# A change to a kernel

A Trainium2 kernel in Tile. Each change is traced through the code before it is run; then its result is given, and at the end why.

## The inputs

From the reference program:

~~~python
D_MODEL = 1024
BATCH = 1
SEQ = 1024
DEPTH = 2
DEC_BATCH = 8
DEC_SEQ = 1
PAST_LEN = 4096
PAGE_SIZE = 128
N_A = DEPTH // 2
N_B = DEPTH - N_A
D_A = D_MODEL
DK_A = 128
H_A = D_A // DK_A
DV_A = D_A // H_A
CHUNK_A = 32
LB_FLOOR = 1e-30
H_B = D_MODEL // 128
NOPE = 128
ROPE_DIM = 64
V_DIM = 128
Q_LORA = 384
KV_LORA = 256
ROPE_THETA = 10000.0
Q_BLOCK = 128
SCALE = (NOPE + ROPE_DIM) ** -0.5
MASK_VALUE = -1e30
D_FF = ((8 * D_MODEL // 3 + 255) // 256) * 256
EPS = 1e-6
kernel_name = 'yoco_hgrn2_mla_decoder_step'
_drawn_inputs = setup_inputs
def setup_inputs(seed: int = 0) -> dict:
    key = jax.random.key(seed)
    ks = jax.random.split(key, 24)
    f32 = jnp.float32
    def nrm(k, shape, fan_in):
        return jax.random.normal(k, shape, f32) * (fan_in ** -0.5)
    def gain(k, shape):
        return 1.0 + 0.05 * jax.random.normal(k, shape, f32)
    n_pages = PAST_LEN // PAGE_SIZE
    n_used = DEC_BATCH * n_pages
    n_pool = n_used + max(1, n_used // 4)
    page_table = jax.random.permutation(ks[5], n_pool)[:n_used].reshape(DEC_BATCH, n_pages).astype(jnp.int32)
    return {
        'x_prompt': jax.random.normal(ks[0], (BATCH, SEQ, D_MODEL), f32),
        'x_sample': jax.random.normal(ks[1], (DEC_BATCH, DEC_SEQ, D_MODEL), f32),
        'state_hgrn': 0.3 * jax.random.normal(ks[2], (N_A, DEC_BATCH, H_A, DK_A, DV_A), f32),
        'cache_kv_latent': jax.random.normal(ks[3], (n_pool, PAGE_SIZE, KV_LORA), f32),
        'cache_k_rope': jax.random.normal(ks[4], (n_pool, PAGE_SIZE, ROPE_DIM), f32),
        'page_table': page_table,
        'norm_gains': gain(ks[6], (DEPTH, 4, D_MODEL)),
        'w_ffn_in': nrm(ks[7], (DEPTH, D_MODEL, 2 * D_FF), D_MODEL),
        'w_ffn_out': nrm(ks[8], (DEPTH, D_FF, D_MODEL), D_FF),
        'w_in_a': nrm(ks[9], (N_A, D_MODEL, 4 * D_A), D_MODEL),
        'lb_logits': 0.5 * jax.random.normal(ks[10], (N_A, D_A), f32),
        'g_norm_a': gain(ks[11], (N_A, D_A)),
        'w_out_a': nrm(ks[12], (N_A, D_A, D_MODEL), D_A),
        'kv_norm': gain(ks[13], (D_MODEL,)),
        'w_dkv': nrm(ks[14], (D_MODEL, KV_LORA + ROPE_DIM), D_MODEL),
        'kv_a_norm': gain(ks[15], (KV_LORA,)),
        'w_ukv': nrm(ks[16], (KV_LORA, H_B * (NOPE + V_DIM)), KV_LORA),
        'w_dq': nrm(ks[17], (N_B, D_MODEL, Q_LORA), D_MODEL),
        'q_a_norm': gain(ks[18], (N_B, Q_LORA)),
        'w_uq': nrm(ks[19], (N_B, Q_LORA, H_B * (NOPE + ROPE_DIM)), Q_LORA),
        'w_out_b': nrm(ks[20], (N_B, H_B * V_DIM, D_MODEL), H_B * V_DIM),
    }
def setup_inputs(seed=0):
    import zlib
    import numpy as np
    out = dict(_drawn_inputs(seed))
    spreads = {}
    factors = {}
    for name, (base, spread) in spreads.items():
        noise = np.random.default_rng([zlib.crc32(name.encode()), seed]).standard_normal(out[name].shape)
        drawn = base * np.exp(spread * noise) if base else spread * noise
        out[name] = jnp.asarray(drawn.astype(out[name].dtype))
    for name, factor in factors.items():
        out[name] = (out[name] * factor).astype(out[name].dtype)
    return out
~~~

## The kernel

This version passes the check below. Parts that the changes do not touch are left out, as marked.

~~~python
import itertools
from contextlib import ExitStack
import concourse.bass as bass
import concourse.tile as tile
from concourse import mybir
from concourse._compat import with_exitstack
F32 = mybir.dt.float32
F32R = mybir.dt.float32r
BF16 = mybir.dt.bfloat16
U8 = mybir.dt.uint8
I32 = mybir.dt.int32
AF = mybir.ActivationFunctionType
ALU = mybir.AluOpType
AX = mybir.AxisListType
P = 128
D = 1024
KC = D // P
SEQ = 1024
NB = 8
# ... lines 20 to 25 stand in the diff
EPS = 1e-6
LAT = 256
ROPE = 64
QL = 384
NPG = 32
PAGE = 128
SCALE = (128 + 64) ** -0.5
class Core:
    def __init__(self, ctx, tc, c):
        self.tc, self.nc, self.ctx = tc, tc.nc, ctx
        nc = self.nc
        tc.keep_in_program_order(nc.scalar.preload_act_table_set("natural_log_exp_and_others"))
        self.const = ctx.enter_context(tc.tile_pool(name="const", bufs=1))
        self.rp = ctx.enter_context(tc.tile_pool(name="rp", bufs=1))
        self.ps = ctx.enter_context(tc.tile_pool(name="ps", bufs=8, space=bass.MemoryType.PSUM))
        self.wp = ctx.enter_context(tc.tile_pool(name="wp", bufs=3))
        self.ident = self.const.tile([P, P], F32, name="ident")
        nc.sync.dma_start(out=self.ident, in_=c["ident"])
        self.one = self.const.tile([P, P], F32, name="one")
        nc.vector.memset(self.one, 1.0)
        self.one32 = self.const.tile([P, P], F32, name="one32")
        nc.vector.memset(self.one32, 1.0 / 32)
        self.eps = self.const.tile([P, 1], F32, name="eps")
        nc.vector.memset(self.eps, EPS)
        self.xpool = None
        self.early, self.ahead = [], {}
        self.accs = None
        self.pre = None
        self.open_x()
    def open_x(self):
        self.xh, self.xl = [None] * NS, [None] * NS
        self.xpool = self.right("xpool")
# ... lines 58 to 72 left out
    def right(self, name, bufs=1):
        st = ExitStack()
        return st, st.enter_context(self.tc.tile_pool(name=name, bufs=bufs, side="right", reuse_waits="tile"))
    def x_tiles(self, pool, spans):
        for s in spans:
            self.xh[s] = pool.tile([P, KC, W], F32R, name=f"xh{s}")
            self.xl[s] = pool.tile([P, KC, W], F32R, name=f"xl{s}")
# ... lines 80 to 84 left out
    def new_acc(self):
        return self.accs[1].tile([P, KC, W], F32, name="acc", tag="acc")
    def psum(self):
        return self.ps.tile([P, 512], F32, name="ps", tag="ps")
    def load_gains(self, rows, among):
# ... lines 90 to 92 left out
        cols = self.const.tile([P, n], F32, name="gains")
# ... lines 94 to 98 left out
        def turn():
            pt = self.psum()
            nc.tensor.transpose(pt[:, :n], nat[:n, :], self.ident[:n, :n])
            nc.vector.tensor_copy(cols, pt[:, :n])
        self.turn_gains = turn
        return cols
    def split(self, hi, lo, src, lo_eng=None):
        self.nc.scalar.copy(hi, src)
        (lo_eng or self.nc.vector).tensor_tensor(out=lo, in0=src, in1=hi, op=ALU.subtract)
    def weight(self, src, a, b, gain=None, pool=None, nb=2, place=None, eng=None):
        if self.early:
            return self.early.pop(0)
        nc = self.nc
        n = a * b
        raw = self.wp.tile([P, 1024], F32, name="raw", tag="raw", bufs=2)
        if place:
            wh, wl = place
        else:
            nb = 3 if pool is None else nb
            pool = pool or self.wp
            w = pool.tile([P, 2, 1024], F32R, name="w", tag="w", bufs=nb)
            wh, wl = w[:, 0], w[:, 1]
        rv = raw[:, :n].rearrange("p (a b) -> p a b", a=a)
        for dst, sp in (src if isinstance(src, list) else [(slice(0, b), src)]):
            nc.sync.dma_start(out=rv[:, :, dst], in_=sp)
        if gain is not None:
            nc.gpsimd.tensor_tensor(out=rv, in0=rv, in1=gain.unsqueeze(2).to_broadcast([P, a, b]), op=ALU.mult)
        nc.scalar.copy(wh[:, :n], raw[:, :n])
        eng = eng or (nc.vector if gain is not None else nc.gpsimd)
        for o in range(0, n, 512):
            sl = slice(o, min(o + 512, n))
            eng.tensor_tensor(out=wl[:, sl], in0=raw[:, sl], in1=wh[:, sl], op=ALU.subtract)
        return (wh[:, :n].rearrange("p (a b) -> p a b", a=a), wl[:, :n].rearrange("p (a b) -> p a b", a=a))
# ... lines 132 to 150 stand in the diff
        if (n, s) in self.ahead:
            return self.ahead.pop((n, s))
        pp = self.psum()[:, :W]
        self.mm3(pp, [((wt[0][:, j, :], wt[1][:, j, :]), self.xterm(j, s)) for j in range(KC)])
        return pp
    def rstd(self, pool, srcs, ones, n, out=None, tags=("rs_m", "rs_y", "rs_q"), exp=False):
        nc = self.nc
        pv = self.psum()[:, :W]
        for i, t in enumerate(srcs):
            nc.tensor.matmul(pv, lhsT=ones, rhs=t, start=i == 0, stop=i == len(srcs) - 1)
        m, y, q = (pool.tile([P, W], F32, name=i, tag=i) for i in tags)
        nc.scalar.activation(out=m, in_=pv, func=AF.Identity, scale=1.0 / n, bias=self.eps)
        if exp:
            nc.scalar.activation(out=y, in_=m, func=AF.Ln)
            nc.scalar.activation(out=y, in_=y, func=AF.Exp, scale=-0.5)
        else:
            nc.scalar.activation(out=y, in_=pv, func=AF.Abs_reciprocal_sqrt, scale=1.0 / n, bias=self.eps)
        nc.scalar.activation(out=q, in_=y, func=AF.Square)
        nc.vector.scalar_tensor_tensor(out=q, in0=q, scalar=-0.5, in1=m, op0=ALU.mult, op1=ALU.mult)
        out = y if out is None else out
        nc.vector.scalar_tensor_tensor(out=out, in0=q, scalar=1.5, in1=y, op0=ALU.add, op1=ALU.mult)
        yield
        return out
    def put_x(self, s, c, y, gain):
        nc = self.nc
        xh, xl = self.xh[s][:, c, :], self.xl[s][:, c, :]
        if gain is None:
            nc.scalar.copy(xh, y)
            nc.vector.tensor_tensor(out=xl, in0=y, in1=xh, op=ALU.subtract)
        else:
            nc.scalar.activation(out=xh, in_=y, func=AF.Copy, scale=gain[:, c:c + 1])
            nc.vector.scalar_tensor_tensor(out=xl, in0=y, scalar=gain[:, c:c + 1], in1=xh, op0=ALU.mult, op1=ALU.subtract)
    def new_r(self, s):
        return self.rp.tile([P, W], F32, name=f"r{s}", tag=f"r{s}")
class Squares:
    def __init__(self, k, pool, tag="sq", bufs=5, rev=0):
        self.rev = rev
        self.k, self.pool, self.tag, self.bufs, self.ready, self.n = k, pool, tag, bufs, [], 0
    def add(self, src, eng=None, place=None):
# ... lines 190 to 196 left out
    def flush(self):
        k = self.k
        while len(self.ready) >= 4:
            if self.n == 0:
                self.ps = k.psum()
            for i in (range(4), (3, 2, 1, 0), (3, 0, 1, 2), (1, 0, 3, 2))[self.rev]:
                k.nc.tensor.matmul(self.ps[32 * i:32 * i + 32, :W], lhsT=k.one[:, :32], rhs=self.ready[i], start=self.n == 0, stop=self.n == KC - 4, tile_position=(0, 32 * i))
            self.n += 4
            self.ready = self.ready[4:]
    def rstd(self, out=None, tags=("rs_m", "rs_y", "rs_q"), exp=False):
        self.flush()
        yield
        t = self.pool.tile([P, W], F32, name=tags[0], tag=tags[0])
        self.k.nc.scalar.copy(t, self.ps[:, :W])
        yield
        return (yield from self.k.rstd(self.pool, [t], self.k.one32, D, out, tags, exp))
def result(gen):
    while True:
        try:
            next(gen)
        except StopIteration as e:
            return e.value
KN = {
    'hgrn': {'first': (3, 1, 2, 3), 'lags': (1, 1), 'fp': 4, 'fs': 4, 'rev1': 0, 'rev2': 0, 'rate': 2, 'rate0': 0},
    'ffn0': {'first': (1, 1, 3, 4), 'lags': (1, 0), 'fp': 5, 'fs': 4, 'rev1': 0, 'rev2': 0, 'rate': 2, 'rate0': 0},
    'mla': {'first': (2, 1, 1, 4), 'lags': (1, 1), 'fp': 3, 'fs': 6, 'rev1': 3, 'rev2': 3, 'rate': 2, 'rate0': 0},
    'fills': (2, 3, 4, 5, 7, 8, 10, 11, 12, 13),
    'early': (8, 1),
    'ev': (0, 0, 1),
    'm1': 2,
    'm2': 3,
    'm3': 4,
    'hm': 2,
    'ho': 1,
    'groups': ((0, 4), (4, 7), (7, 8)),
    'brate': 2,
    'pace': (8, 26, 13),
    'ahead': 3,
# ... lines 235 to 241 stand in the diff
    def products(s):
        sq = Squares(k, pool, rev=kn['rev1'])
        for c in range(KC):
            outf(s, c)
            sq.add(acc[s][:, c:c + 1, :])
            if c == kn['fp']:
                sq.flush()
            yield sq
    def norm(s, sq):
        last = s == NS - 1
        for _ in range(lags[0]):
            yield
        r1 = yield from sq.rstd()
        s2 = Squares(k, pool, rev=kn['rev2'])
# ... lines 256 to 267 stand in the diff
            elif c < 2:
                ss.append(k.rp.tile([P, W], F32, name=f"ss{c}", tag=f"ss{c}"))
                nc.scalar.activation(out=ss[c], in_=y, func=AF.Square)
            else:
                nc.scalar.activation(out=xs, in_=y, func=AF.Square)
# ... lines 273 to 282 stand in the diff
    def catch_up(n):
        while behind and n:
            if next(behind[0], behind) is behind:
                behind.pop(0)
            n -= 1
    for s in range(NS):
# ... lines 289 to 297 stand in the diff
    catch_up(-1)
    return rs
EV = KN['ev']
def load_x(k, x_prompt, x_sample, g_next, x_d, tile_x, tile_y, pool):
    nc = k.nc
    tiles = [(t, o, min(P, W - o)) for t, o in enumerate(range(0, W, P))]
    xs, ys = {}, {}
    def fetch(s):
        xs[s] = []
        for t, o, n in tiles:
            t0 = s * W + o
            m = min(n, SEQ - t0)
            if s == 0:
                xt = k.x0[t]
            else:
                xt = tile_x()
                nc.sync.dma_start(out=xt[:m, :], in_=x_prompt[0, t0:t0 + m, :])
            if m < n:
                nc.sync.dma_start(out=xt[m:n, :], in_=x_sample[:, 0, :])
            xs[s].append(xt)
    def turn(s):
        y = ys[s] = tile_y()
        for t, o, n in tiles:
            for hf in range(2):
                pt = k.psum()
                for j in range(4):
                    c = 4 * hf + j
                    nc.tensor.transpose(pt[:, j * n:(j + 1) * n], xs[s][t][:n, c * P:(c + 1) * P], k.ident[:n, :n])
                pv = pt[:, :4 * n].rearrange("p (j n) -> p j n", j=4)
                (nc.scalar.copy if hf and EV[s] else nc.vector.tensor_copy)(y[:, 4 * hf:4 * hf + 4, o:o + n], pv)
# ... lines 328 to 368 left out
def finish_out(k, pool, outf, acc, g_post, x_d, y_prompt, y_sample):
    nc = k.nc
    tiles = [(t, o, min(P, W - o)) for t, o in enumerate(range(0, W, P))]
# ... lines 372 to 374 left out
    places = ("xh0", "xl0", "xh1")
    ys, sums, turned = {}, {}, {}
    def turn(s, c):
        i = next(i for i, (lo, hi) in enumerate(groups) if lo <= c < hi)
        lo, hi = groups[i]
# ... lines 380 to 383 left out
        for t, o, n in tiles:
# ... lines 385 to 387 left out
            if c == hi - 1:
                src, cols = turned[t][:n, :(hi - lo) * P], slice(lo * P, hi * P)
# ... lines 390 to 392 left out
    def close(s, xs):
# ... lines 394 to 398 left out
        nc.scalar.activation(out=y, in_=v, func=AF.Abs_reciprocal_sqrt, scale=1.0 / D, bias=k.eps)
        nc.vector.tensor_tensor(out=q, in0=y, in1=y, op=ALU.mult)
        nc.vector.scalar_tensor_tensor(out=q, in0=q, scalar=-0.5, in1=m, op0=ALU.mult, op1=ALU.mult)
        nc.vector.scalar_tensor_tensor(out=y, in0=q, scalar=1.5, in1=y, op0=ALU.add, op1=ALU.mult)
        for t, o, n in tiles:
            yt = ys[s][t][:n]
            for hf in range(2):
                yield
                pt = k.psum()
                for j in range(4):
                    nc.tensor.transpose(pt[:n, j * P:(j + 1) * P], xs[:, 4 * hf + j, o:o + n], k.ident)
                cols = slice(512 * hf, 512 * hf + 512)
                nc.vector.scalar_tensor_tensor(out=yt[:, cols], in0=yt[:, cols], scalar=y[:n, t:t + 1], in1=pt[:n, :], op0=ALU.mult, op1=ALU.add)
# ... lines 412 to 417 left out
    for s in range(NS):
        for c in range(KC):
            outf(s, c)
            if c == 0:
                xs = k.xpool[1].tile([P, KC, W], F32, name="xs", tag=places[s])
                nc.sync.dma_start(out=xs, in_=x_d[s])
            for _ in range(KN['brate'] if c and behind is not None else 0):
                next(behind, None)
            if c:
                turn(s, c - 1)
        for _ in behind or ():
            pass
# ... lines 430 to 489 stand in the diff
def out_chunk(k, wt, G, fs, s, dc):
    po = k.psum()[:, :W]
    ds = slice(dc * P, (dc + 1) * P)
    k.mm3(po, [((wt[f][0][:, 0, ds], wt[f][1][:, 0, ds]), G[f, s]) for f in fs])
    return po
class OutProj:
    def __init__(self, k, w_out, o_dram):
        self.k, self.w_out, self.o_dram, self.wt = k, w_out, o_dram, {}
        self.low, self.acc, self.kept = None, None, None
    def weight(self, f, pool=None, place=None):
        self.wt[f] = self.k.weight(self.w_out[f * P:(f + 1) * P, :].unsqueeze(1), 1, D, None, pool, H - 3 if self.low is None else 1, place, self.k.nc.vector if pool is not None else None)
    def load(self, s, hs):
        k = self.k
        for i, x in enumerate((k.xh, k.xl)):
            k.nc.sync.dma_start(out=x[s][:, hs, :].bitcast(F32), in_=self.o_dram[hs, i, :, s * W:(s + 1) * W].rearrange("h p t -> p h t"))
    def part(self, f, dc):
        return tuple(w[:, 0, dc * P:(dc + 1) * P] for w in self.wt[f])
    def first(self, n, heads=H - 1):
        k = self.k
        self.partial, self.loaded = n, heads
        self.load(0, slice(0, heads))
        k.xpool2[0].close()
        self.kept, pool = k.right("kept")
        self.sums = [pool.tile([P, KC, W], F32, name="sums")]
        yield from self.add_up(0, n, lambda f: k.xterm(f, 0))
    def first2(self, n):
        k = self.k
        self.partial = self.loaded = n
        self.sums = self.acc[:2]
        st, pool = k.right("o")
# ... lines 520 to 526 left out
    def add_up(self, s, n, term):
        k = self.k
        for dc in range(KC):
            po = k.psum()[:, :W]
# ... lines 531 to 533 left out
    def run(self, end):
        k, nc = self.k, self.k.nc
        with ExitStack() as st:
# ... lines 537 to 540 left out
            op = st.enter_context(k.tc.tile_pool(name="op", bufs=1, reuse_waits="tile"))
            acc, f0, done = self.acc, self.partial, self.loaded
# ... lines 543 to 545 left out
            if len(self.sums) == 1:
                parts = ((1, slice(0, done)), (0, slice(done, H)), (1, slice(done, H)))
            else:
                parts = ((0, slice(done, H)), (1, slice(done, H)))
            for s, hs in parts:
                self.load(s, hs)
            po = [k.psum()[:, :W] for dc in range(KC)]
# ... lines 553 to 555 left out
            def outf(s, dc):
                to = acc[s][:, dc, :]
# ... lines 558 to 572 left out
class HgrnGates:
    def __init__(self, k, lbl):
        nc = k.nc
        n = H
        t = lambda name: k.const.tile([P, n], F32, name=name)
        p, e, rs, lbm, self.oml, self.dlb, self.roml, self.nlb = (t(f"lb{i}") for i in range(8))
        nc.vector.tensor_tensor(out=e, in0=lbl, in1=lbl, op=ALU.subtract)
        nc.scalar.activation(out=e, in_=e, func=AF.Exp)
        nc.vector.reciprocal(rs, e)
        nc.vector.tensor_tensor(out=p, in0=e, in1=rs, op=ALU.mult)
        nc.vector.tensor_tensor(out=e, in0=p, in1=p, op=ALU.subtract)
        nc.vector.tensor_scalar(out=lbm, in0=e, scalar1=1e-30, scalar2=None, op0=ALU.max)
        nc.vector.tensor_tensor(out=self.dlb, in0=e, in1=lbm, op=ALU.subtract)
        nc.vector.tensor_scalar(out=self.oml, in0=e, scalar1=-1.0, scalar2=1.0, op0=ALU.mult, op1=ALU.add)
        nc.vector.tensor_scalar(out=lbm, in0=lbm, scalar1=float(2.0 ** 50), scalar2=None, op0=ALU.mult)
        nc.scalar.activation(out=lbm, in_=lbm, func=AF.Ln)
        nc.vector.reciprocal(self.roml, self.oml)
        self.loglb = t("loglb")
        nc.vector.tensor_scalar(out=self.loglb, in0=lbm, scalar1=-50.0 * 0.6931471805599453, scalar2=None, op0=ALU.add)
        nc.vector.tensor_scalar(out=self.nlb, in0=self.loglb, scalar1=-1.0, scalar2=None, op0=ALU.mult)
def hgrn_first(w_in):
    w_in = w_in.rearrange("(c p) f -> p c f", p=P)
    return [(w_in[:, :, t * D:t * D + P], KC, P) for t in (1, 0)]
SMALL = (16, 8, 4, 2, 1, 0)
def hgrn(k, c, w_in, gnorm, lbl, state, load, st_p, st_s, o_dram, v_dram, out):
    nc, tc = k.nc, k.tc
    w_in = w_in.rearrange("(c p) f -> p c f", p=P)
    CH = 4
    HW_ = CH * P
    HT = T // 2
    out.low = ExitStack()
    bp, ip, vp, gp, lp = (out.low.enter_context(tc.tile_pool(name=n, bufs=m, reuse_waits="tile")) for n, m in (("bp", 2), ("ip", 1), ("vp", 2), ("big", 1), ("lp", 2)))
    with ExitStack() as st:
        tp = st.enter_context(tc.tile_pool(name="tp", bufs=1, reuse_waits="tile"))
        hp = st.enter_context(tc.tile_pool(name="hp", bufs=2, reuse_waits="tile"))
# ... lines 608 to 613 left out
        xs = iter([(vp, "vn"), (vp, "vn"), (ip, "lin_i"), (bp, "b"), (bp, "b"), (vp, "vn")])
        ys = itertools.cycle([lambda: gp.tile([P, KC, W], F32, name="y0", tag="big"), lambda: lp.tile([P, KC, W], F32, name="y0", tag="lin")])
        loads = load(lambda: (lambda pool, tag: pool.tile([P, D], F32, name="xt", tag=tag))(*next(xs)), lambda: next(ys)(), tp)
# ... lines 617 to 624 left out
        def proj(h):
# ... lines 626 to 632 left out
            for n, name in enumerate("fqig"):
# ... lines 634 to 664 left out
                if name == "f":
                    for hf in range(2):
                        x = f[:, hf * HT:(hf + 1) * HT]
                        tw = ip.tile([P, T], F32, name="tw", tag="lin_i")
                        t1, t2 = tw[:, :HT], tw[:, HT:]
# ... lines 670 to 678 left out
                    fs = hp.tile([P, NB], F32, name="fs")
# ... lines 680 to 723 left out
                x = tp.tile([P, HW_], F32, name="X", bufs=4)
# ... lines 725 to 784 left out
                kn = tp.tile([P, HW_], F32, name="kn")
# ... lines 786 to 794 left out
                    Sn = tp.tile([P, P], F32, name="S", bufs=8)
# ... lines 796 to 842 left out
                    sq = tp.tile([P, HW_], F32, name="X", bufs=4)[:, :W]
# ... lines 844 to 920 left out
        out.weight(3, None, (b_tile(), ip.tile([P, 1024], F32R, name="w", tag="lin_i")))
        fill = out.first(4)
        for i, _ in enumerate(recs[H - 1][0]):
            if i % KN['hm'] == KN['ho']:
                next(fill, None)
        for _ in fill:
# ... lines 927 to 931 left out
        out.acc = [lp.tile([P, KC, W], F32, name="acc", tag="lin") for s in range(NS)]
# ... lines 933 to 938 left out
def mla_first(a, g_kv):
    w_dkv = a["w_dkv"].rearrange("(c p) f -> p c f", p=P)
    return [(w_dkv[:, :, j * P:(j + 1) * P], KC, P, g_kv) for j in range(2)]
def mla(k, c, a, o, g_in, g_kv, g_c, g_q, r, x_done, o_dram, later, fill):
    nc, tc = k.nc, k.tc
    w_ukv = a["w_ukv"].rearrange("(c p) f -> p c f", p=P)
    with ExitStack() as st:
        mp = st.enter_context(tc.tile_pool(name="mp", bufs=1, reuse_waits="tile"))
# ... lines 947 to 955 left out
        with tc.tile_pool(name="qp", bufs=1, reuse_waits="tile") as qp:
# ... lines 957 to 966 left out
            with tc.tile_pool(name="ep", bufs=1, reuse_waits="tile") as ep:
# ... lines 968 to 971 left out
def mla_in(k, c, a, o, g_in, g_kv, g_c, r, ch, cl, krs, krl, qah, qal, rcos, rsin, cns, krn, cnat):
# ... lines 973 to 975 left out
    with ExitStack() as st:
        ip = st.enter_context(tc.tile_pool(name="ip", bufs=1, reuse_waits="tile"))
# ... lines 978 to 982 left out
        def proj(src, gain, dst, n=None):
# ... lines 984 to 1046 left out
        def run(gens, n):
            for g in gens:
                next(g)
                for _ in range(n):
                    if side and next(side[0], side) is side:
                        side.pop(0)
# ... lines 1053 to 1059 left out
        last = queries(NS - 1)
# ... lines 1061 to 1072 left out
        for _ in g:
            pass
def mla_prompt(k, ep, c, a, w_ukv, g_q, ch, cl, krs, krl, qah, qal, rcos, rsin, qns, qrn, o_dram, pages, first):
# ... lines 1076 to 1079 left out
    with ExitStack() as st:
        vp = st.enter_context(tc.tile_pool(name="vp", bufs=3, reuse_waits="tile"))
        ap = st.enter_context(tc.tile_pool(name="ap", bufs=2, reuse_waits="tile"))
# ... lines 1083 to 1182 left out
            rs = ap.tile([P, 1], F32, name="rs", bufs=4)
# ... lines 1184 to 1239 left out
        for _ in prep(0):
# ... lines 1241 to 1255 left out
        for _ in att:
            next(fill, None)
        for _ in fill:
            pass
class Pinned:
    def __init__(self, tc, eng):
        self.tc, self.eng = tc, eng
# ... lines 1263 to 1265 left out
    def __init__(self, k, a, c, pool):
        nc = k.nc
        self.k, self.cn, self.rn, self.dma = k, {}, {}, k.nc.gpsimd
        self.cache_c = a["cache_kv_latent"].rearrange("n (r u) x -> (n r) (u x)", u=8)
        self.cache_r = a["cache_k_rope"].rearrange("n (r u) x -> (n r) (u x)", u=8)
        self.c, self.table = c, a["page_table"].rearrange("b (q g) -> g (b q)", g=8)
        self.idx = pool.tile([P, NB * NPG // 8], I32, name="idx")
# ... lines 1273 to 1287 left out
        at = bass.IndirectOffsetOnAxis(ap=self.idx[:, n:n + 1], axis=0)
# ... lines 1289 to 1300 left out
    pool, tag, bufs = where
    return pool.tile(shape, F32, name=name, tag=tag, bufs=bufs)
def turn(DVE, cn, rn, t):
    to = t.rearrange("p n u i -> p u n i")
# ... lines 1305 to 1319 left out
M = 32
# ... lines 1321 to 1325 left out
def sample_first(k, w_ukv, pages, old, ep, pool, qns, QS):
    nc = k.nc
    raw, w = (k.wp, "raw", 2), (k.wp, "w", 3)
# ... lines 1329 to 1344 left out
        for _ in range(EARLY[1] if h >= EARLY[0] else 0):
# ... lines 1346 to 1354 left out
def mla_sample(k, c, w_ukv, pages, old, pick, SA, cns, krn, cnat, qrn, QS, o_dram, later, fill):
    nc, tc = k.nc, k.tc
    NE, TB = 2, 4
    with ExitStack() as st:
        sp = st.enter_context(tc.tile_pool(name="sp", bufs=1, reuse_waits="tile"))
# ... lines 1360 to 1362 left out
        cp = turning.enter_context(tc.tile_pool(name="cp", bufs=1, reuse_waits="tile"))
        more = [(cp, f"c{i}", 1) for i in range(6)]
# ... lines 1365 to 1380 left out
        todo, last = [], {}
# ... lines 1382 to 1391 left out
        def load(now):
            while todo and todo[0][0] <= now:
                _, n, gather, where = todo.pop(0)
                gather(n, where)
# ... lines 1396 to 1399 left out
        def queries():
            qrb = qrn.rearrange("p h b -> p b h")
            for i in range(4):
                rows = slice(M * i, M * i + M)
                for f in range(4):
                    fs = slice(M * f, M * f + M)
                    (nc.scalar.copy if f % 2 else DVE.tensor_copy)(QB[rows, :, f:8:4, i, :].rearrange("p b j h -> p j b h"), QS[fs, :, :, :])
                for f in range(2):
                    fs = slice(M * f, M * f + M)
# ... lines 1409 to 1419 left out
        def scores(b):
            sc, raw = k.psum(), []
# ... lines 1422 to 1463 left out
        def latent(b):
            E = lambda m: ES[b % NE][:, m * H:m * H + M]
            po = k.psum()
# ... lines 1467 to 1480 left out
            to = olT[:, :, :, b]
# ... lines 1482 to 1485 left out
        for _ in pages.rest:
            pass
        idle = iter(())
        S, C, L = ({b: f(b) if 0 <= b < NB else idle for b in range(-2, NB + 2)} for f in (scores, softmax, latent))
        for b in range(NB + 2):
# ... lines 1491 to 1502 left out
            for i in range(8):
# ... lines 1504 to 1509 left out
                load(8 * b + i)
                if (b, i) == (NB, 1):
                    turning.close()
                if (b - NB, i) in FILLS:
                    next(fill, None)
        wr = up_half(k, w_ukv, 1, [place([P, 1024], "wu", (old, t, 1)) for t in ("rcos", "rsin")])
# ... lines 1516 to 1519 left out
        osh, osl = (k.rp.tile([P, H * NB], F32R, name="os", tag=t) for t in ("ss0", "ss1"))
        k.split(osh, osl, pf[:, :H * NB])
        for i, t in ((0, osh), (1, osl)):
            nc.sync.dma_start(out=o_dram[:, i, :, SEQ:T].rearrange("h p b -> p h b"), in_=t.bitcast(F32).rearrange("p (h b) -> p h b", h=H))
        for _ in fill:
            pass
@with_exitstack
def tile_yoco_step(ctx, tc, a, c, o, phases=("hgrn", "ffn0", "mla", "ffn1")):
    k = Core(ctx, tc, c)
    nc = tc.nc
    rows = [
        a["norm_gains"].rearrange("l i (c p) -> (l i c) p", p=P),
        a["kv_norm"].rearrange("(c p) -> c p", p=P),
        a["kv_a_norm"].rearrange("(c p) -> c p", p=P),
        a["q_a_norm"].rearrange("l (c p) -> (l c) p", p=P),
        a["lb_logits"].rearrange("l (c p) -> (l c) p", p=P),
        a["g_norm_a"].rearrange("l (c p) -> (l c) p", p=P),
    ]
    cols = k.load_gains(rows, k.first_x(a["x_prompt"]))
    gain = lambda l, i: cols[:, (l * 4 + i) * 8:(l * 4 + i) * 8 + 8]
    lbl, gnorm = cols[:, 77:85], cols[:, 85:93]
# ... lines 1541 to 1557 stand in the diff
        nxt = phases[n + 1] if n + 1 < len(phases) else None
# ... lines 1559 to 1571 stand in the diff
            out = OutProj(k, a["w_out_a"][0], od)
            hgrn(k, c, a["w_in_a"][0], gnorm, lbl, a["state_hgrn"], load, o["state_hgrn_prompt"], o["state_hgrn_sample"], od, vd, out)
            r = out.run(end)
        elif ph == "mla":
            od = dram.tile([H, 2, P, T], F32, name="od_b")
            out = OutProj(k, a["w_out_b"][0], od)
            def first():
                k.accs = ()
                k.open_x()
                out.acc = [k.new_acc() for s in range(NS)]
                yield from out.first2(3)
# ... lines 1583 to 1589 stand in the diff
    t = np.arange(P)
    u = np.arange(32)
    lev = np.zeros((P, 6, 32), np.float32)
    for n, h in enumerate(SMALL):
        if h:
            m = (u[:, None] // (2 * h) == u[None, :] // (2 * h)) & (u[:, None] // h < u[None, :] // h)
        else:
            m = np.eye(32)
        lev[:, n, :] = np.tile(m, (4, 1))
    half = ROPE // 2
    inv = (10000.0 ** (-np.arange(half) / half)).astype(np.float32)
# ... lines 1601 to 1611 left out
_INS = [
    "x_prompt", "x_sample", "state_hgrn", "cache_kv_latent", "cache_k_rope", "page_table",
    "norm_gains", "w_ffn_in", "w_ffn_out", "w_in_a", "lb_logits", "g_norm_a", "w_out_a",
    "kv_norm", "w_dkv", "kv_a_norm", "w_ukv", "w_dq", "q_a_norm", "w_uq", "w_out_b",
]
_OUTS = {
    "y_prompt": (1, SEQ, D),
    "y_sample": (NB, 1, D),
# ... lines 1620 to 1634 left out
        return nc.dram_tensor(name, a.shape, mybir.dt.from_np(a.dtype), kind="ExternalInput").ap()
# ... lines 1636 to 1639 left out
        for i, (n, shape) in enumerate(_OUTS.items())
# ... lines 1641 to 1645 left out
~~~

## The check

Each version is built for the chip and then run in the instruction-level simulator with its race detector on. The run must end, and the outputs must be finite and agree with the reference within bounds. A version can fail by a data race, a semaphore race, a deadlock, NaN or inf, wrong values, a read of memory that it has not written, or a refusal by the build. The simulator fills memory that was never written with NaN and refuses most reads of bytes that still belong to an earlier tile. Tile gives a tile its slot at its first write; tiles of one tag take their slots in the order in which the code first writes them, while other ready work may be reordered; a deadlock over slots is found when the kernel is built.

## Change 1, to the kernel above

~~~diff
--- before.py
+++ after.py
@@ -20,6 +20,7 @@
 T = SEQ + NB
 NS = 3
 W = T // NS
+Q = W // 2
 FF = 2816
 NF = FF // P
 H = 8
@@ -132,19 +133,20 @@
     def prefetch(self, reqs, pool=None):
         self.early = [self.weight(*q, None, pool) if len(q) == 3 else self.weight(*q) for q in reqs]
     def open_pre(self):
-        self.pre, pool = self.right("pre", 2)
-        return pool
+        self.pre = self.right("pre", 2)
+        return self.pre[1]
     def close_pre(self):
         if self.pre is not None:
-            self.pre.close()
+            self.pre[0].close()
             self.pre = None
-    def mm3(self, out, terms, first=True, last=True):
+    def mm3(self, out, terms, first=True, last=True, more=False):
         nc = self.nc
         n = len(terms)
+        skip = {"skip_group_check": True} if more else {}
         for i, ((wh, wl), (ah, al)) in enumerate(terms):
-            nc.tensor.matmul(out, lhsT=wh, rhs=ah, start=first and i == 0, stop=False)
-            nc.tensor.matmul(out, lhsT=wh, rhs=al, start=False, stop=False)
-            nc.tensor.matmul(out, lhsT=wl, rhs=ah, start=False, stop=last and i == n - 1)
+            nc.tensor.matmul(out, lhsT=wh, rhs=ah, start=first and i == 0, stop=False, **skip)
+            nc.tensor.matmul(out, lhsT=wh, rhs=al, start=False, stop=False, **skip)
+            nc.tensor.matmul(out, lhsT=wl, rhs=ah, start=False, stop=last and i == n - 1, **skip)
     def xterm(self, k, s):
         return (self.xh[s][:, k, :], self.xl[s][:, k, :])
     def xproduct(self, wt, s, n=None):
@@ -235,7 +237,7 @@
     'pvl': 2,
     'pre': 0,
 }
-def finish(k, pool, outf, acc, g_post, g_next, x_d, prefetch, at, kn):
+def finish(k, pool, outf, acc, g_post, g_next, x_d, prefetch, at, kn, gated=None):
     first, lags = kn['first'], kn['lags']
     nc = k.nc
     rs = [None] * NS
@@ -256,12 +258,13 @@
         ss = []
         for c in range(KC):
             y = acc[s][:, c, :]
-            xs = pool.tile([P, W], F32, name="xs", tag="xs", bufs=6)
+            xs = pool.tile([P, W], F32, name="xs", tag="xs", bufs=4 if gated else 6)
             nc.sync.dma_start(out=xs, in_=x_d[s][:, c, :])
             nc.vector.scalar_tensor_tensor(out=y, in0=y, scalar=g_post[:, c:c + 1], in1=r1, op0=ALU.mult, op1=ALU.mult)
             (nc.vector if last and c % 3 == 2 else nc.gpsimd).tensor_tensor(out=y, in0=y, in1=xs, op=ALU.add)
-            k.put_x(s, c, y, g_next)
-            if not last:
+            if not gated:
+                k.put_x(s, c, y, g_next)
+            if not last or gated:
                 s2.add(acc[s][:, c:c + 1, :], None, xs)
                 if c == kn['fs']:
                     s2.flush()
@@ -273,10 +276,15 @@
                 (nc.vector if c % 2 else nc.gpsimd).tensor_tensor(out=ss[c % 2], in0=ss[c % 2], in1=xs, op=ALU.add)
             yield
         nc.scalar.dma_start(out=x_d[s], in_=acc[s])
-        if not last:
+        if not last or gated:
             for _ in range(lags[1]):
                 yield
-            rs[s] = yield from s2.rstd(k.new_r(s))
+            r = rs[s] = yield from s2.rstd(k.new_r(s))
+            for c in range(KC if gated else 0):
+                xs = pool.tile([P, W], F32, name="xs", tag="xs", bufs=4)
+                nc.vector.scalar_tensor_tensor(out=xs, in0=acc[s][:, c, :], scalar=g_next[:, c:c + 1], in1=r, op0=ALU.mult, op1=ALU.mult)
+                k.split(k.xh[s][:, c, :], k.xl[s][:, c, :], xs, nc.gpsimd if last and c % 2 else None)
+                yield
         else:
             rs[s] = lambda pool, tags: result(k.rstd(pool, ss, k.one, D, k.new_r(s), tags))
     behind = []
@@ -289,9 +297,12 @@
         for i, sq in enumerate(products(s)):
             if s == at and i == 0:
                 prefetch()
-            catch_up(kn['rate'] if i else kn['rate0'])
+            catch_up(3 if gated else kn['rate'] if i else kn['rate0'])
         behind.append(norm(s, sq))
-    for i, m in enumerate(first):
+    if gated:
+        for _ in gated.before():
+            catch_up(3)
+    for i, m in enumerate(() if gated else first):
         n, s = divmod(i, NS - 1)
         catch_up(m)
         k.ahead[n, s] = k.xproduct(k.early[n], s)
@@ -430,60 +441,203 @@
         behind = close(s, xs)
     for _ in behind:
         pass
-LAST = 3
-def ffn_first(w_in):
-    w_in = w_in.rearrange("(c p) f -> p c f", p=P)
-    return [(w_in[:, :, :P], KC, P), (w_in[:, :, FF:FF + P], KC, P)]
-def ffn(k, w_in, w_out, r, end):
+LAST, GROUP = 3, 2
+PLAIN, AHEAD = 4, 2
+PRODUCTS = (("A11", "B11"), ("S1", "T1"), ("S2", "T2"), ("S4", "B22"), ("S3", "T3"), ("A12", "B21"), ("A22", "T4"))
+NP_ = len(PRODUCTS)
+KH = KC // 2
+class Gated:
+    def __init__(self, k, w_in, g_d):
+        self.k, self.w_in, self.g_d = k, w_in.rearrange("(c p) f -> p c f", p=P), g_d
+        self.parts, self.half, self.X, self.plain_w = {}, None, {}, {}
+        self.making = itertools.chain(*(self.make(f) for f in range(PLAIN, NF)))
+        self.made = 0
+    def columns(self, f, i):
+        return self.w_in[:, :, i * FF + f * P:i * FF + (f + 1) * P]
+    def plain_weights(self, f):
+        if f < PLAIN and f not in self.plain_w:
+            place = None
+            if f == 0:
+                ts = [self.k.pre[1].tile([P, 2, T if i else 1024], F32R, name="w", tag=f"w{i}", bufs=1) for i in range(2)]
+            self.plain_w[f] = [self.k.weight(self.columns(f, i), KC, P, place=(ts[i][:, 0, :1024], ts[i][:, 1, :1024]) if f == 0 else None) for i in range(2)]
+    def new_gs(self):
+        return self.k.pre[1].tile([P, 2, W], F32R, name="gs", tag="gs", bufs=2)
+    def store(self, f, s, gs):
+        self.k.nc.scalar.dma_start(out=self.g_d[f, :, :, s * W:(s + 1) * W], in_=gs.bitcast(F32))
+    def plain(self, f, s):
+        k, nc = self.k, self.k.nc
+        wg, wu = self.plain_w[f]
+        pg = k.xproduct(wg, s)
+        a = k.rp.tile([P, W], F32, name="a", tag=f"ss{(f * NS + s) % 2}")
+        nc.scalar.activation(out=a, in_=pg, func=AF.Silu)
+        yield
+        pu = k.xproduct(wu, s)
+        nc.vector.tensor_tensor(out=a, in0=pu, in1=a, op=ALU.mult)
+        gs = self.new_gs()
+        k.split(gs[:, 0], gs[:, 1], a)
+        self.store(f, s, gs)
+        yield
+    def before(self):
+        for f in range(AHEAD):
+            self.plain_weights(f)
+            for s in range(NS - 1):
+                yield from self.plain(f, s)
+    def ahead(self, n):
+        while self.made < n and next(self.making, False) is not False:
+            self.made += 1
+    def slot(self):
+        if self.half is None:
+            t = self.k.wp.tile([P, 2, 1024], F32R, name="w", tag="w", bufs=3)
+            self.half = t[:, 1]
+            return t[:, 0]
+        h, self.half = self.half, None
+        return h
+    def make(self, f):
+        k, nc = self.k, self.k.nc
+        A = []
+        for i in range(2):
+            raw = k.wp.tile([P, 1024], F32, name="raw", tag="raw", bufs=2)
+            nc.sync.dma_start(out=raw.rearrange("p (a b) -> p a b", a=KC), in_=self.columns(f, i))
+            A += [raw[:, :512], raw[:, 512:]]
+        src = dict(zip(("A11", "A12", "A21", "A22"), A))
+        how = {"S1": ("A21", "A22", ALU.add), "S2": ("S1", "A11", ALU.subtract), "S4": ("A12", "S2", ALU.subtract), "S3": ("A11", "A21", ALU.subtract)}
+        for name, _ in PRODUCTS:
+            if name in how:
+                a, b, op = how[name]
+                src[name] = self.pool.tile([P, 512], F32, name="S", bufs=2)
+                nc.gpsimd.tensor_tensor(out=src[name], in0=src[a], in1=src[b], op=op)
+            w = self.slot()
+            hi, lo = w[:, :512], w[:, 512:1024]
+            k.split(hi, lo, src[name])
+            self.parts[f, name] = [t.rearrange("p (a b) -> p a b", a=KH) for t in (hi, lo)]
+            yield True
+    def tokens(self, s, places):
+        k, nc = self.k, self.k.nc
+        view = lambda i, j: [x[s][:, i * KH:(i + 1) * KH, j * Q:(j + 1) * Q] for x in (k.xh, k.xl)]
+        B11, B12, B21, B22 = (view(i, j) for i in range(2) for j in range(2))
+        for name, B in zip(("B11", "B21", "B22"), (B11, B21, B22)):
+            self.X[s, name] = B
+        t, d = (self.pool.tile([P, KH, Q], F32, name=i) for i in "td")
+        minus = lambda eng, out, a, b: eng.tensor_tensor(out=out, in0=a, in1=b, op=ALU.subtract)
+        plus = lambda out, a, b: nc.vector.tensor_tensor(out=out, in0=a, in1=b, op=ALU.add)
+        for name, a, b in (("T3", B22, B12), ("T1", B12, B11), ("T2", B22, None), ("T4", B21, None)):
+            if b:
+                minus(nc.gpsimd, d, a[1], b[1])
+                minus(nc.vector, t, a[0], b[0])
+                yield
+                plus(t, t, d)
+            else:
+                minus(nc.vector, t, a[0], t)
+                yield
+                plus(t, t, a[1])
+            yield
+            X = self.X[s, name] = places.pop(0)
+            k.split(X[0], X[1], t)
+            yield
+    def visit(self, f):
+        k, nc = self.k, self.k.nc
+        A, C, t1, t2, t5, gs = {}, {}, {}, {}, {}, {}
+        temp = lambda name, s: self.pool.tile([P, Q], F32, name=f"{name}{s}")
+        for name, xname in PRODUCTS:
+            wh, wl = self.parts.pop((f, name))
+            for s in range(NS):
+                xh, xl = self.X[s, xname]
+                if name == "A11":
+                    A[s] = k.psum()[:, :Q]
+                elif name in ("S1", "A12"):
+                    C[s] = k.psum()[:, :Q]
+                to = C[s] if name in ("S1", "S4", "A12") else A[s]
+                more = name not in ("A11", "S1", "A12")
+                k.mm3(to, [((wh[:, j, :], wl[:, j, :]), (xh[:, j, :], xl[:, j, :])) for j in range(KH)], not more, True, more)
+                if name == "A11":
+                    t1[s] = temp("t1", s)
+                    nc.scalar.copy(t1[s], to)
+                elif name == "S1":
+                    t5[s] = temp("t5", s)
+                    nc.scalar.copy(t5[s], to)
+                elif name == "S2":
+                    t2[s] = temp("t2", s)
+                    nc.scalar.copy(t2[s], to)
+                elif name == "S4":
+                    nc.vector.tensor_tensor(out=t2[s], in0=to, in1=t2[s], op=ALU.add)
+                    nc.scalar.activation(out=t2[s], in_=t2[s], func=AF.Silu)
+                elif name == "S3":
+                    nc.vector.tensor_tensor(out=t5[s], in0=to, in1=t5[s], op=ALU.add)
+                    nc.vector.tensor_tensor(out=t5[s], in0=t5[s], in1=t2[s], op=ALU.mult)
+                    gs[s] = self.new_gs()
+                    k.split(gs[s][:, 0, Q:], gs[s][:, 1, Q:], t5[s])
+                elif name == "A12":
+                    nc.vector.tensor_tensor(out=t1[s], in0=to, in1=t1[s], op=ALU.add)
+                    nc.scalar.activation(out=t1[s], in_=t1[s], func=AF.Silu)
+                else:
+                    nc.vector.tensor_tensor(out=t1[s], in0=to, in1=t1[s], op=ALU.mult)
+                    k.split(gs[s][:, 0, :Q], gs[s][:, 1, :Q], t1[s])
+                    self.store(f, s, gs[s])
+            yield
+    def run(self, then):
+        k = self.k
+        with k.tc.tile_pool(name="fa", bufs=1, reuse_waits="tile") as self.pool:
+            accs = [k.new_acc() for i in range(2)] if k.accs else []
+            room = [t.bitcast(F32R).rearrange("p c w -> p (c w)")[:, i * 2 * KH * Q:(i + 1) * 2 * KH * Q].rearrange("p (i c w) -> p i c w", i=2, c=KH) for t in accs for i in range(2)]
+            places = [self.pool.tile([P, 2, KH, Q], F32R, name=f"X{i}") for i in range(4 * NS - len(room))] + room
+            places = [(t[:, 0], t[:, 1]) for t in places]
+            forming = itertools.chain(*(self.tokens(s, places) for s in range(NS)))
+            plain = [(f, NS - 1) for f in range(AHEAD)] + [(f, s) for f in range(AHEAD, PLAIN) for s in range(NS)]
+            for n, (f, s) in enumerate(plain):
+                self.plain_weights(min(f + (s < NS - 1) if f < AHEAD else f, PLAIN - 1))
+                for _ in self.plain(f, s):
+                    for _ in range(3):
+                        next(forming, None)
+                if s == NS - 2:
+                    self.plain_weights(f + 1)
+                if n == len(plain) - 1:
+                    self.ahead(1)
+            for _ in forming:
+                pass
+            for f in range(PLAIN, NF):
+                if f == NF - 1:
+                    then()
+                for i, _ in enumerate(PRODUCTS):
+                    if i == 0:
+                        steps = self.visit(f)
+                    self.ahead((f - PLAIN) * NP_ + i + 5)
+                    next(steps)
+def ffn(k, gated, w_out, g_d, end):
     nc, tc = k.nc, k.tc
-    w_in = w_in.rearrange("(c p) f -> p c f", p=P)
+    G, wo = {}, {}
+    def fetch(f, new, pool=None):
+        if (f, 0) not in G:
+            t = new([P, 2, T])
+            nc.sync.dma_start(out=t.bitcast(F32), in_=g_d[f])
+            for s in range(NS):
+                G[f, s] = tuple(t[:, i, s * W:(s + 1) * W] for i in range(2))
+        if f not in wo:
+            wo[f] = k.weight(w_out[f * P:(f + 1) * P, :].unsqueeze(1), 1, D, None, pool)
+    def then():
+        fetch(0, lambda shape: k.pre[1].tile(shape, F32R, name="w", tag="w1", bufs=1))
+    gated.run(then)
     with ExitStack() as st:
         accp = st.enter_context(tc.tile_pool(name="accp", bufs=1, reuse_waits="tile"))
+        gp = st.enter_context(tc.tile_pool(name="gp", bufs=2, reuse_waits="tile"))
         acc = [k.new_acc() if k.accs is not None and s < NS - 1 else accp.tile([P, KC, W], F32, name=f"acc{s}") for s in range(NS)]
-        gp = st.enter_context(tc.tile_pool(name="gp", bufs=2, reuse_waits="tile"))
-        G = {}
-        wo = {}
-        def inp(f):
-            wg = k.weight(w_in[:, :, f * P:(f + 1) * P], KC, P)
-            wu = k.weight(w_in[:, :, FF + f * P:FF + (f + 1) * P], KC, P)
+        f = 0
+        while f < NF - LAST:
+            fs = range(f, min(f + (GROUP if f else 1), NF - LAST))
             for s in range(NS):
-                if callable(r[s]):
-                    r[s] = r[s](gp, ("u", "a", "u"))
-                pg = k.xproduct(wg, s, 0)
-                a = gp.tile([P, W], F32, name="a")
-                nc.vector.tensor_tensor(out=a, in0=pg, in1=r[s], op=ALU.mult)
-                nc.scalar.activation(out=a, in_=a, func=AF.Silu)
-                pu = k.xproduct(wu, s, 1)
-                u = gp.tile([P, W], F32, name="u")
-                nc.vector.tensor_tensor(out=u, in0=pu, in1=r[s], op=ALU.mult)
-                nc.gpsimd.tensor_tensor(out=u, in0=u, in1=a, op=ALU.mult)
-                gh = gp.tile([P, W], F32R, name="gh", bufs=NS * LAST + 1)
-                gl = gp.tile([P, W], F32R, name="gl", bufs=NS * LAST + 1)
-                k.split(gh, gl, u)
-                G[f, s] = (gh, gl)
-                if s == 0:
-                    wo[f] = k.weight(w_out[f * P:(f + 1) * P, :].unsqueeze(1), 1, D, None, gp if f < NF - 1 else None)
-                yield
-        units = [inp(f) for f in range(NF)]
-        for f, n in ((0, NS - 1), (1, NS - 1), (0, 1)):
-            for _ in range(n):
-                next(units[f])
-        for f in range(1, NF):
-            if f < NF - 1:
-                for _ in units[f]:
-                    pass
+                for dc in range(KC):
+                    n = fs[-1] + 1 + s
+                    if dc == 0 and s < 2 and n < NF:
+                        fetch(n, lambda shape: gp.tile(shape, F32R, name="G", bufs=4), gp if n % 2 else None)
+                    po = out_chunk(k, wo, G, fs, s, dc)
+                    if f == 0:
+                        nc.scalar.copy(acc[s][:, dc, :], po)
+                    else:
+                        nc.vector.tensor_tensor(out=acc[s][:, dc, :], in0=po, in1=acc[s][:, dc, :], op=ALU.add)
+            f = fs[-1] + 1
             k.close_pre()
-            if f <= NF - LAST:
-                for s in range(NS):
-                    for dc in range(KC):
-                        po = out_chunk(k, wo, G, [f - 1], s, dc)
-                        if f == 1:
-                            nc.scalar.copy(acc[s][:, dc, :], po)
-                        else:
-                            nc.vector.tensor_tensor(out=acc[s][:, dc, :], in0=po, in1=acc[s][:, dc, :], op=ALU.add)
+        for f in range(NF - LAST, NF):
+            fetch(f, lambda shape: gp.tile(shape, F32R, name="G", bufs=4), gp if f % 2 else None)
         def outf(s, dc):
-            if dc == 0:
-                next(units[NF - 1])
             po = out_chunk(k, wo, G, range(NF - LAST, NF), s, dc)
             nc.vector.tensor_tensor(out=acc[s][:, dc, :], in0=po, in1=acc[s][:, dc, :], op=ALU.add)
         return end(st, outf, acc)
@@ -1541,17 +1695,11 @@
     dram = ctx.enter_context(tc.tile_pool(name="dram", bufs=1, space=bass.MemoryType.DRAM))
     x_d = dram.tile([NS, P, KC, W], F32, name="x_d")
     pre = {"hgrn": gain(0, 0), "ffn0": gain(0, 2), "mla": None, "ffn1": gain(1, 2)}
-    firsts = {
-        "hgrn": lambda: hgrn_first(a["w_in_a"][0]),
-        "ffn0": lambda: ffn_first(a["w_ffn_in"][0]),
-        "mla": lambda: mla_first(a, cols[:, 64:72]),
-        "ffn1": lambda: ffn_first(a["w_ffn_in"][1]),
-    }
+    firsts = {"hgrn": lambda: hgrn_first(a["w_in_a"][0]), "mla": lambda: mla_first(a, cols[:, 64:72])}
+    g_d = dram.tile([NF, P, 2, T], F32, name="g_d")
+    gated = {f"ffn{l}": Gated(k, a["w_ffn_in"][l], g_d) for l in range(2)}
     k.prefetch(firsts[phases[0]]())
     load = lambda *tiles: load_x(k, a["x_prompt"], a["x_sample"], pre[phases[0]], x_d, *tiles)
-    if phases[0] != "hgrn":
-        with tc.tile_pool(name="ld", bufs=2, reuse_waits="tile") as lp:
-            r = [g() for g in load(lambda: lp.tile([P, D], F32, name="xt"), lambda: lp.tile([P, KC, W], F32, name="y0"), lp)]
     for n, ph in enumerate(phases):
         l = 0 if ph in ("hgrn", "ffn0") else 1
         gi = 0 if ph in ("hgrn", "mla") else 2
@@ -1559,13 +1707,15 @@
         def end(st, outf, acc):
             prefetch, at = None, 1
             if ph in ("hgrn", "mla") and nxt is not None:
-                prefetch = lambda: k.prefetch(firsts[nxt](), k.open_pre())
+                def prefetch():
+                    k.open_pre()
+                    gated[nxt].plain_weights(0)
             elif nxt is not None:
                 prefetch, at = lambda: k.prefetch(firsts[nxt]()), NS - 1
             fp = st.enter_context(tc.tile_pool(name="fin", bufs=1, reuse_waits="tile"))
             if nxt is None:
                 return finish_out(k, fp, outf, acc, a["norm_gains"][l, gi + 1], x_d, o["y_prompt"], o["y_sample"])
-            return finish(k, fp, outf, acc, gain(l, gi + 1), pre[nxt], x_d, prefetch, at, KN[ph])
+            return finish(k, fp, outf, acc, gain(l, gi + 1), pre[nxt], x_d, prefetch, at, KN[ph], gated.get(nxt))
         if ph == "hgrn":
             od = dram.tile([H, 2, P, T], F32, name="od_a")
             vd = dram.tile([H, NB, P], F32, name="vd")
@@ -1583,7 +1733,7 @@
             mla(k, c, a, o, gain(1, 0), cols[:, 64:72], cols[:, 72:74], cols[:, 74:77], r, k.close_x, od, lambda: [out.weight(f) for f in range(3)], first())
             r = out.run(end)
         else:
-            r = ffn(k, a["w_ffn_in"][l], a["w_ffn_out"][l], r, end)
+            r = ffn(k, gated[ph], a["w_ffn_out"][l], g_d, end)
     k.close_x()
 def constants():
     import numpy as np
~~~

### Trace

1. Hunks in order.
- `Q = W // 2`: T = 1032, W = 344, Q = 172.
- `open_pre`/`close_pre`: `self.pre` is now the pair (stack, pool).
- `mm3`: new flag `more`, passing `skip_group_check`.
- `finish`: `gated` argument; tag `xs` at 4 slots; `put_x` skipped; normalised x split into `xh/xl` after `s2.rstd`; `gated.before()` replaces `k.ahead`.
- `Gated`: chunks f 0..3 plain, 4..21 by seven products; tags `w0`, `w1`, `gs` in `pre`, `ss0/ss1` in `rp`, `w`, `raw` in `wp`, pool `fa`, PSUM tag `ps`, DRAM `g_d`.
- `ffn`: fetches G from `g_d`; tags `G` (4), `w` in `gp` (2) and `wp` (3).
- Top level: `g_d`, `gated`, new prefetch.

2. Algebra. With Winograd's names, P1=A11·B11, P5=S1·T1, P6=S2·T2, P3=S4·B22, P7=S3·T3, P2=A12·B21, P4=A22·T4.
- `tokens`: T3=B22−B12, T1=B12−B11, T2=B22hi−t+B22lo=B22−T1, and "T4"=B21−T2, which is −T4.
- Bank A holds P1, then P1+P6 (copied to `t2`), then +P7, then −P4. The last is C21.
- Bank C holds P5 (copied to `t5`), then P5+P3. So `t2` = P1+P6+P5+P3 = C12, then Silu.
- `t5` = P1+P6+P7+P5 = C22, times silu(C12), goes to columns `Q:`.
- `t1` = P1+P2 = C11, Silu, times C21, goes to `:Q`.
- `raw[:, :512]` is chunks 0..3 of the contraction, and i=0 is the gate. All four quadrants are right.

3. Reopened accumulation. `more` matmuls use `start=False` on A[s] after `nc.scalar.copy(t1[s], to)`. The Trainium skill, page "PSUM — Partial Sum Buffer", says `last_mm` changes no bits, ScalarE/VectorE accesses leave the bits alone, and a synchronised mid-group read is allowed. A[s] and C[s] are separate `ps` tiles, each one bank, so no `start` clears the other's bits.

4. PSUM slots. A visit takes 3 A tiles, 3 C tiles at S1 and 3 more C tiles at A12. The first C[s] is last read at S4, before A12, so at most 6 of 8 are held. `Squares.ps` is held across `before()`, but is freed by copies that depend on no plain product.

5. Weight slots in `wp`, tag `w`, 3 slots, two parts per tile.
- At step i, `ahead((f-PLAIN)*7+i+5)` has written parts 0..g+4 before visit step g is traced.
- g even: part g+4 opens tile g/2+2; the live tiles are g/2..g/2+2, which is three. Tile g/2−1 was last read at g−1, already traced.
- g odd: part g+4 fills the second half of tile (g−1)/2+2.
- 18·7 = 126 parts is even, so no half is left over.
- Start: `ahead(1)` follows the last plain (3,2), so both f=3 tiles are free.

6. Plain weights. f=0 lives in `w0`/`w1`. `before()` loads f=1 into two `wp` slots.
- In `run`: n=0 and n=1 ask for f=0 and f=1, both present. n=2 loads f=2: `wg` takes the third slot, and `wu` waits for f=1's `wg`, last read at n=1.
- After (2,1), `plain_weights(3)` is traced while f=2's tiles still have readers in (2,2). `wg3` takes the slot of f=1's `wu`. `wu3` needs `wg2` released, whose last reader is `k.xproduct(wg, s)` of (2,2), traced later.
- That matmul needs only `wg2`, x and a PSUM slot, and Tile may reorder ready work while the copy into `wu3` waits for its slot. No `w` first write is needed in between, so there is no cycle.

7. Tags `raw` and `S`, 2 slots each.
- Both raws of f are read until A12 and A22. The next f's DMAs come after, in order.
- S tiles come in the order S1, S2, S4, S3. S4 reads S2 and takes S1's slot; S1's readers (its split and S2) come earlier. S3 takes S2's slot after S4.
- GpSimd chains S1→S2→S4 on the same partitions in SBUF, tracked by Tile.

8. Tag `gs`, 2 slots (`bufs=2`). In `visit`, S3 allocates `gs[0]`, `gs[1]`, `gs[2]`, and each is released only by `self.store(f, s, gs[s])` in step A22.
- Three tiles are open in code order against two slots. The split into `gs[2]` must wait for `store` of s=0.
- That store needs the A22 products on A[0], A12 on a new C[0], and parts A12 and A22. None of them reads `gs[2]` or `t5[2]`.
- A22 for s=2 writes `gs[2][:, :, :Q]` later in code than its first write. The next visit's `t5[2]` copy follows the split's read.
- PSUM: during the stall, 3 A tiles and 3 C tiles are held, and A[0] frees after A22 for s=0.
- With ready work reordered, the wait resolves. This rests on the scheduler passing over a slot-blocked write.

9. `g_d`. Each (f, s) is stored once per layer: f 0,1 for s 0,1 in `before`, the rest in `run`, with both column halves written before the store. `then()` fetches f=0 into `w1` ([P,2,T], same size) after all readers of plain f=0. `wo[0]` needs a `wp` slot at f=21: parts up to 122 are written (tile 61), and the visit has done 118. Tile 59 (parts 118, 119) is live, tile 60 is live, tile 61 is live. `wo[0]` must be first written before tile 62 (part 124), so it waits for step 119, whose parts exist. Then `wo[0]`, 60 and 61 are live; tile 62 waits for step 121, which has its parts. Part 123 is in tile 61. This closes.

10. Output loop. Groups are [0], [1,2], …, [17,18], then the tail 19..21.
- Group [0] fetches 1 and 2. Group [1,2] fetches 3 and 4, so G has 4 live.
- `wo` odd in `gp` (2 slots): 1 and 3. Even in `wp`: 2 and 4.
- Group [17,18] fetches 19 and 20; 21 follows after 17 is done.
- `close_pre` runs after group [0], the last reader of `w1`.

11. `room` in ffn1. `k.accs` is set by left-out `open_x` lines. Each part is 2·4·172 = 1376 elements, and two fill 8·344 = 2752. Two new `acc` tiles are written by `k.split` through an F32R bitcast, and read only after. The later `new_acc` waits for their release at the last visit. The slot count of the tag is left out.

12. Space in ffn0. `fa` holds 12·5504 + 2·2752 + 4096 + 9·688 ≈ 80 KiB. x is 64.5 KiB, `wp` 32 KiB, `pre` 8192+8256+5504 ≈ 21.5 KiB, `rp` about 7 KiB, `const` about 2 KiB. The sum is about 207 KiB. In bytes: 81856 (`t` temps padded to 704: 66048+5504+4096+6336 = 81984), 66048, 32768, 21952, 6880, and 1536 plus gains about 500 and gate tiles 288. That is about 211,960 against about 212,800. It fits only if left-out lines hold under about 1 KB more in the long-lived pools. ffn1 saves 22016 B in `fa` but pays 22016 B for `accs`, so the margin is the same.

13. Weighing. No certain fault follows from the printed lines. Ranked risks: space refusal with a margin near 1 KB, a slot deadlock on `gs` (closed by `self.store` for s=0 not depending on `gs[2]`), and rounding from the seven-product form, limited by the hi/lo splits. The riskiest new access is the third `gs` write. The forecast is a pass.

Verdict before the run: it passes the check (chance of passing: 57 in 100).

### Result

The version deadlocked.

~~~text
DeadlockException: Deadlock detected!
Tile raw_15554 (needed by I-15556, InstDMACopy from kernel.py::124) is waiting for a slot of tag 'raw' (without tag= or offset=, a tile's tag is its name) of pool 'wp' (bufs=2); all of that tag's slots are held by raw_15346, raw_15348.
Tile gs_15791 (needed by I-15792, InstTensorCopy from kernel.py::107) is waiting for a slot of tag 'gs' (without tag= or offset=, a tile's tag is its name) of pool 'pre' (bufs=2); all of that tag's slots are held by gs_15757, gs_15774.
If the tiles on a line above must be live at the same time, raise bufs= for their tag or give some of them another tag.
  line 1792, in kernel: with tile.TileContext(nc, schedule_with_timeline_sim=True) as tc:
~~~

## Trying a fix

Raw_15554 and its DMA I-15556 come from `weight` at line 124: the call for `wo[0]` in `then()`. Both `raw` slots belong to `make(21)`, whose last readers are the splits of parts A12 and A22, numbers 124 and 125. They first-write `w` tile 62, which the code opens after `wo[0]`'s `w` tile, and tiles of one tag are first written in code order. So `wo[0]` waits for `raw`, `raw` for tile 62, and tile 62 for `wo[0]`. Step 9 counted only `w`. The `gs` line follows: gs_15791, third of that visit, waits for a store that needs A22. The early `then()` set this off. A repair must trace `wo[0]` after part 125; after step i = 2 keeps the fetch within the visit, whereas more `raw` slots cost space.

~~~diff
--- before.py
+++ after.py
@@ -596,6 +596,4 @@
                 pass
             for f in range(PLAIN, NF):
-                if f == NF - 1:
-                    then()
                 for i, _ in enumerate(PRODUCTS):
                     if i == 0:
@@ -603,4 +601,6 @@
                     self.ahead((f - PLAIN) * NP_ + i + 5)
                     next(steps)
+                    if f == NF - 1 and i == 2:
+                        then()
 def ffn(k, gated, w_out, g_d, end):
     nc, tc = k.nc, k.tc
~~~

At i = 2 `ahead(126)` has traced every part, so tile 62 precedes `wo[0]` and both raws can be released. `wo[0]` then takes the slot of parts 120 and 121, whose readers are already traced. A22 can run, so the store for s=0 frees the third `gs` write, as in earlier visits. No tile is added. Left-out slot counts and values not yet compared could still fail; a pass is likelier than not. Chance of passing: 73 in 100.

The patched version passed the check.

The run confirms that the late `then()` removes both waits; it was not made on a chip. The patch cures the fault for the check, moving only the place of `then()` in the code. Two `gs` slots sufficed unchanged. "A repair must trace `wo[0]` after part 125" is false: by the printed slot counts, part 124 frees one `raw` and opens tile 62. That earlier place was not run.

## Why change 1 failed

Two tags form one cycle when a call holds a place in one tag's order while it waits for the other tag, and the holders of that other tag need a later place in the first. Before the change, each `weight` call in `ffn` split its `raw` into its own `w` tile before the next call, so both tags advanced together. `make` keeps two raws across several `w` tiles, which ended that protection.

On a chip. The build stops while the instructions are being ordered, so no program exists and nothing reaches a chip.

The trace in hindsight. Step 9 went wrong. It traced `wo[0]` at f = 21 through the `w` tag only and ended "This closes". `weight` also allocates `raw`, and step 7 had noted "Both raws of f are read until A12 and A22". Step 9 had itself said that `wo[0]` "must be first written before tile 62 (part 124)". Joining these two facts gives the cycle.

Step 8 closed on "With ready work reordered, the wait resolves". It named parts A12 and A22 among the store's needs, but did not check that they could be made at f = 21. Once they can, its conclusion holds: the patched version passes with two `gs` slots. Step 12's space risk was not met. Its figure 81856 is wrong: the terms it lists sum to 81,840, or 81,984 with the padding, and its total uses the latter. Step 13's "No certain fault follows from the printed lines" was false, and the `raw` cycle is missing from its ranked risks.

To carry over. When a call is inserted into a running pipeline, list every tag it allocates and count the tiles of each tag whose last reader comes later in code. A count above `bufs`, the new tile included, is a build deadlock risk, and is certain where each reader that could free a slot needs a tile that tag order places after one whose write depends on the waiting tile.
